# Splitting the short-convolution projections into gate-times-value and output-gate units and reordering them

A Trainium2 kernel in Tile, reviewed for correctness before it was run.

## The reference

~~~python
import math
import jax, jax.numpy as jnp
from jax import lax
import numpy as np
D_MODEL = 1024
BATCH = 1
SEQ = 512
DEPTH = 2
N_META = 16
N_A = DEPTH // 2
N_B = DEPTH - N_A
N_HEADS = 8
HEAD_DIM = D_MODEL // N_HEADS
D_FF = 2816
CONV_WIDTH = 3
BLOCK = 128
PAD = (-N_META) % BLOCK
LN_EPS = 1e-5
DEEPNORM_ALPHA = (2 * DEPTH) ** 0.25
DEEPNORM_BETA = (8 * DEPTH) ** -0.25
NEG_INF = -1e30
kernel_name = "yoco_shortconv_fox_macaron_deepnorm"
def layer_norm(x, g, b):
    xf = x.astype(jnp.float32)
    mu = jnp.mean(xf, axis=-1, keepdims=True)
    var = jnp.mean(jnp.square(xf - mu), axis=-1, keepdims=True)
    y = (xf - mu) * lax.rsqrt(var + LN_EPS) * g.astype(jnp.float32) + b.astype(jnp.float32)
    return y.astype(x.dtype)
def swiglu(x, wg, wu, wd):
    return (jax.nn.silu(x @ wg) * (x @ wu)) @ wd
def short_conv(x, w_in, w_conv, w_out):
    bgate, cgate, val = jnp.split(x @ w_in, 3, axis=-1)
    u = cgate * val
    y = lax.conv_general_dilated(
        u, w_conv[:, None, :].astype(u.dtype),
        window_strides=(1,), padding=[(CONV_WIDTH - 1, 0)],
        dimension_numbers=("NWC", "WIO", "NWC"),
        feature_group_count=D_MODEL)
    return (bgate * y) @ w_out
def shared_kv(h, kv_w, f_bias):
    bsz, L, _ = h.shape
    kvf = h @ kv_w
    k = kvf[..., :D_MODEL].reshape(bsz, L, N_HEADS, HEAD_DIM)
    v = kvf[..., D_MODEL:2 * D_MODEL].reshape(bsz, L, N_HEADS, HEAD_DIM)
    f_logit = (kvf[..., 2 * D_MODEL:] + f_bias).astype(jnp.float32)
    log_f = jax.nn.log_sigmoid(f_logit)
    pad4 = ((0, 0), (PAD, 0), (0, 0), (0, 0))
    k = jnp.pad(k, pad4).transpose(0, 2, 1, 3)
    v = jnp.pad(v, pad4).transpose(0, 2, 1, 3)
    log_f = jnp.pad(log_f, ((0, 0), (PAD, 0), (0, 0)))
    c = jnp.cumsum(log_f, axis=1).transpose(0, 2, 1)
    return k, v, c
def forgetting_attention(h, w_q, w_o, k, v, c):
    bsz, L, _ = h.shape
    Lp = L + PAD
    n_blocks = Lp // BLOCK
    scale = 1.0 / math.sqrt(HEAD_DIM)
    q = (h @ w_q).reshape(bsz, L, N_HEADS, HEAD_DIM)
    q = jnp.pad(q, ((0, 0), (PAD, 0), (0, 0), (0, 0))).transpose(0, 2, 1, 3)
    k_pos = jnp.arange(Lp)
    def one_block(i):
        start = i * BLOCK
        qb = lax.dynamic_slice_in_dim(q, start, BLOCK, axis=2)
        cq = lax.dynamic_slice_in_dim(c, start, BLOCK, axis=2)
        s = jnp.einsum("bhqd,bhkd->bhqk", qb, k).astype(jnp.float32) * scale
        s = s + cq[..., :, None] - c[..., None, :]
        q_pos = start + jnp.arange(BLOCK)
        mask = (k_pos[None, :] <= q_pos[:, None]) & (k_pos[None, :] >= PAD)
        s = jnp.where(mask, s, NEG_INF)
        p = jax.nn.softmax(s, axis=-1)
        return jnp.einsum("bhqk,bhkd->bhqd", p.astype(v.dtype), v)
    o = lax.map(one_block, jnp.arange(n_blocks))
    o = o.transpose(1, 0, 3, 2, 4).reshape(bsz, Lp, D_MODEL)[:, PAD:]
    return o @ w_o
def setup_inputs(seed: int = 0) -> dict:
    key = jax.random.key(seed)
    ks = jax.random.split(key, 20)
    f32 = jnp.float32
    def nrm(k, shape, scale):
        return jax.random.normal(k, shape, f32) * scale
    d_s = D_MODEL ** -0.5
    f_s = D_FF ** -0.5
    x = nrm(ks[0], (BATCH, SEQ, D_MODEL), 1.0)
    meta = nrm(ks[1], (N_META, D_MODEL), 1.0)
    ffn1_wg = nrm(ks[2], (DEPTH, D_MODEL, D_FF), d_s)
    ffn1_wu = nrm(ks[3], (DEPTH, D_MODEL, D_FF), d_s)
    ffn1_wd = nrm(ks[4], (DEPTH, D_FF, D_MODEL), f_s * DEEPNORM_BETA)
    ffn2_wg = nrm(ks[5], (DEPTH, D_MODEL, D_FF), d_s)
    ffn2_wu = nrm(ks[6], (DEPTH, D_MODEL, D_FF), d_s)
    ffn2_wd = nrm(ks[7], (DEPTH, D_FF, D_MODEL), f_s * DEEPNORM_BETA)
    ln_gain = 1.0 + nrm(ks[8], (DEPTH, 3, D_MODEL), 0.02)
    ln_bias = nrm(ks[9], (DEPTH, 3, D_MODEL), 0.02)
    conv_w_in = nrm(ks[10], (N_A, D_MODEL, 3 * D_MODEL), d_s)
    conv_w = nrm(ks[11], (N_A, CONV_WIDTH, D_MODEL), CONV_WIDTH ** -0.5)
    conv_w_out = nrm(ks[12], (N_A, D_MODEL, D_MODEL), d_s * DEEPNORM_BETA)
    w_k = nrm(ks[13], (D_MODEL, D_MODEL), d_s)
    w_v = nrm(ks[14], (D_MODEL, D_MODEL), d_s * DEEPNORM_BETA)
    w_f = nrm(ks[15], (D_MODEL, N_HEADS), d_s * 0.5)
    kv_w = jnp.concatenate([w_k, w_v, w_f], axis=1)
    f_bias = 3.0 + nrm(ks[16], (N_HEADS,), 0.5)
    attn_w_q = nrm(ks[17], (N_B, D_MODEL, D_MODEL), d_s)
    attn_w_o = nrm(ks[18], (N_B, D_MODEL, D_MODEL), d_s * DEEPNORM_BETA)
    return {"x": x, "meta": meta,
            "ffn1_wg": ffn1_wg, "ffn1_wu": ffn1_wu, "ffn1_wd": ffn1_wd,
            "ffn2_wg": ffn2_wg, "ffn2_wu": ffn2_wu, "ffn2_wd": ffn2_wd,
            "ln_gain": ln_gain, "ln_bias": ln_bias,
            "conv_w_in": conv_w_in, "conv_w": conv_w, "conv_w_out": conv_w_out,
            "kv_w": kv_w, "f_bias": f_bias,
            "attn_w_q": attn_w_q, "attn_w_o": attn_w_o}
def reference(x, meta, ffn1_wg, ffn1_wu, ffn1_wd, ffn2_wg, ffn2_wu, ffn2_wd,
              ln_gain, ln_bias, conv_w_in, conv_w, conv_w_out, kv_w, f_bias,
              attn_w_q, attn_w_o):
    bsz = x.shape[0]
    h = jnp.concatenate(
        [jnp.broadcast_to(meta.astype(x.dtype)[None], (bsz, N_META, D_MODEL)), x], axis=1)
    k_sh = v_sh = c_sh = None
    for l in range(DEPTH):
        h = layer_norm(DEEPNORM_ALPHA * h + 0.5 * swiglu(h, ffn1_wg[l], ffn1_wu[l], ffn1_wd[l]),
                       ln_gain[l, 0], ln_bias[l, 0])
        if l < N_A:
            mix = short_conv(h, conv_w_in[l], conv_w[l], conv_w_out[l])
        else:
            j = l - N_A
            mix = forgetting_attention(h, attn_w_q[j], attn_w_o[j], k_sh, v_sh, c_sh)
        h = layer_norm(DEEPNORM_ALPHA * h + mix, ln_gain[l, 1], ln_bias[l, 1])
        h = layer_norm(DEEPNORM_ALPHA * h + 0.5 * swiglu(h, ffn2_wg[l], ffn2_wu[l], ffn2_wd[l]),
                       ln_gain[l, 2], ln_bias[l, 2])
        if l == N_A - 1:
            k_sh, v_sh, c_sh = shared_kv(h, kv_w, f_bias)
    return h[:, N_META:]
_drawn_inputs = setup_inputs
def setup_inputs(seed=0):
    import zlib
    import numpy as np
    out = dict(_drawn_inputs(seed))
    spreads = {}
    factors = {'meta': 10.935, 'f_bias': 26.624, 'attn_w_q': 2.986}
    for name, (base, spread) in spreads.items():
        noise = np.random.default_rng([zlib.crc32(name.encode()), seed]).standard_normal(out[name].shape)
        drawn = base * np.exp(spread * noise) if base else spread * noise
        out[name] = __import__('jax').numpy.asarray(drawn.astype(out[name].dtype))
    for name, factor in factors.items():
        out[name] = (out[name] * factor).astype(out[name].dtype)
    return out
~~~

## The kernel before

This version deadlocked:

~~~text
DeadlockException: Deadlock detected!
Tile wh_4429 (needed by I-4431, InstTensorCopy from kernel.py::96) is waiting for a slot of tag 'wh' (without tag= or offset=, a tile's tag is its name) of pool 'wp' (bufs=5); all of that tag's slots are held by wh_4405, wh_4409, wh_4415, wh_4419, wh_4425.
Tile raw_4848 (needed by I-4849, InstDMACopy from kernel.py::109) is waiting for a slot of tag 'raw' (without tag= or offset=, a tile's tag is its name) of pool 'rawp' (bufs=3); all of that tag's slots are held by raw_4423, raw_4828, raw_4838.
If the tiles on a line above must be live at the same time, raise bufs= for their tag or give some of them another tag.
  line 830, in kernel: with _tile.TileContext(nc) as tc:
~~~

~~~python
import math
from contextlib import ExitStack
import concourse.bass as bass
import concourse.tile as tile
from concourse import mybir
from concourse.masks import make_identity
from concourse._compat import with_exitstack
F32 = mybir.dt.float32
F32R = mybir.dt.float32r
I32 = mybir.dt.int32
AF = mybir.ActivationFunctionType
ALU = mybir.AluOpType
AX = mybir.AxisListType
PSUM = bass.MemoryType.PSUM
DRAM = bass.MemoryType.DRAM
P = 128
D = 1024
KD = D // P
S = 512
M = 16
T = S + M
FF = 2816
NF = FF // P
H = 8
DEPTH = 2
ALPHA = (2 * DEPTH) ** 0.25
EPS = 1e-5
NEG = -1e30
QSCALE = 1.0 / math.sqrt(P)
CHUNKS = ((0, 6), (6, 6), (12, 6), (18, 4))
LEAD = 3
LAG = (6, 20)
AHEAD = 3
SPAN = (((0, 264), (264, 264)), ((16, 256), (272, 256), (16, 512)))
HW = 264
KH = KD // 2
@with_exitstack
def trunk_kernel(
    ctx: ExitStack,
    tc: tile.TileContext,
    x, meta,
    ffn1_wg, ffn1_wu, ffn1_wd, ffn2_wg, ffn2_wu, ffn2_wd,
    ln_gain, ln_bias, conv_w_in, conv_w, conv_w_out, kv_w, f_bias,
    attn_w_q, attn_w_o, out,
):
    nc = tc.nc
    cpool = ctx.enter_context(tc.tile_pool(name="cpool", bufs=1))
    act = ctx.enter_context(tc.tile_pool(name="act", bufs=1))
    xp = ctx.enter_context(tc.tile_pool(name="xp", bufs=14))
    hid = ctx.enter_context(tc.tile_pool(name="hid", bufs=12))
    rawp = ctx.enter_context(tc.tile_pool(name="rawp", bufs=3))
    wp = ctx.enter_context(tc.tile_pool(name="wp", bufs=5))
    gup = ctx.enter_context(tc.tile_pool(name="gup", bufs=8))
    nrm = ctx.enter_context(tc.tile_pool(name="nrm", bufs=1))
    tiny = ctx.enter_context(tc.tile_pool(name="tiny", bufs=2))
    dram = ctx.enter_context(tc.tile_pool(name="dram", bufs=1, space=DRAM))
    psp = ctx.enter_context(tc.tile_pool(name="psp", bufs=8, space=PSUM))
    def psum(name):
        return psp.tile([P, 512], F32, tag="ps", name=name)
    def htile(name, dtype=F32R):
        return hid.tile([P, T], dtype, tag="h", name=name)
    def gtile(name, n=T, dtype=F32):
        return gup.tile([P, T + 2], dtype, tag="g", name=name)[:, :n]
    def xtile(name, dtype=F32R):
        return xp.tile([P, KH, HW], dtype, tag="x", name=name)
    ident = cpool.tile([P, P], F32, name="ident")
    make_identity(nc, ident)
    ones_pre = cpool.tile([P, P], F32R, name="ones_pre")
    nc.gpsimd.memset(ones_pre.bitcast(F32), 1.0 / P)
    ones_all = cpool.tile([P, P], F32, name="ones_all")
    nc.gpsimd.memset(ones_all, 1.0 / D)
    tri = cpool.tile([P, P], F32, name="tri")
    nc.gpsimd.memset(tri, 0.0)
    nc.gpsimd.affine_select(
        out=tri, in_=tri, compare_op=ALU.is_ge, fill=NEG, base=0,
        pattern=[[-1, P]], channel_multiplier=1,
    )
    vecs = cpool.tile([P, 120], F32, name="vecs")
    fbias = cpool.tile([H, 1], F32, name="fbias")
    cqT = cpool.tile([P, 4, H], F32, name="cqT")
    y = act.tile([P, KD, T], F32, name="y")
    k_dram = dram.tile([H, P, T], F32, name="k_dram")
    v_dram = dram.tile([H, P, 5 * P], F32, name="v_dram")
    c_dram = dram.tile([H, T], F32, name="c_dram")
    def cols(t, h, layer):
        o, w = SPAN[layer][h]
        return t[:, :, o:o + w]
    def split_w(src, shape):
        n = math.prod(shape)
        wh = wp.tile([P, KD * P], F32R, tag="wh", name="wh")
        wl = wp.tile([P, KD * P], F32R, tag="wl", name="wl")
        if len(shape) == 3:
            a, b = (t[:, :n].rearrange("p (j k n) -> p j k n", j=shape[0], k=shape[1]) for t in (wh, wl))
        else:
            a, b = (t[:, :n].rearrange("p (k n) -> p k n", k=shape[0]) for t in (wh, wl))
        nc.scalar.copy(a, src)
        nc.vector.tensor_tensor(b, src, a.bitcast(F32), ALU.subtract)
        return a, b
    class Weights:
        def __init__(self, w_ap, r0, kn, c0, n):
            self.a, self.r0, self.kn, self.c0, self.n = w_ap, r0, kn, c0, n
            self.raw, self.got = {}, {}
        def load(self, m):
            g = m // 2
            if g not in self.raw:
                raw = rawp.tile([P, KD, 256], F32, tag="raw", name="raw")
                self.raw[g] = raw
                c = self.c0 + g * 256
                nc.sync.dma_start(
                    raw[:, :self.kn, :],
                    self.a[self.r0:self.r0 + self.kn * P, c:c + 256].rearrange("(k p) n -> p k n", p=P))
            return self.raw[g]
        def __call__(self, m):
            if m not in self.got:
                raw = self.load(m)
                g = m - m % 2
                if self.kn <= KH:
                    src = raw[:, :self.kn, :].rearrange("p k (j n) -> p j k n", j=2)
                    wh, wl = split_w(src, (2, self.kn, P))
                    for j in range(2):
                        self.got[g + j] = wh[:, j], wl[:, j]
                else:
                    for j in range(2):
                        self.got[g + j] = split_w(
                            raw[:, :self.kn, j * P:(j + 1) * P], (self.kn, P))
            return self.got[m]
    class Quads:
        def __init__(self, aps):
            self.aps, self.raws, self.got = aps, {}, {}
        def load(self, half):
            if half not in self.raws:
                raw = rawp.tile([P, KD, 256], F32, tag="raw", name="raw")
                raw = raw.rearrange("p (j k) n -> p j k n", j=2)
                self.raws[half] = raw
                for j, a in enumerate(self.aps):
                    nc.sync.dma_start(
                        raw[:, j], a[half * KH * P:(half + 1) * KH * P, :].rearrange(
                            "(k p) n -> p k n", p=P))
            return self.raws[half]
        def part(self, m, half):
            return self.load(half)[:, :, :, m * P:(m + 1) * P]
        def sums(self):
            if "s" in self.got:
                return
            s = wp.tile([P, KD * P], F32, tag="ws", bufs=1, name="s")
            s = s.rearrange("p (j k n) -> p j k n", j=2, k=KH)
            self.got["s"] = s
            a11, a21, a22 = self.part(0, 0), self.part(1, 0), self.part(1, 1)
            nc.vector.tensor_tensor(s, a21, a22, ALU.add)
            nc.vector.tensor_tensor(a21, a11, a21, ALU.add)
            nc.vector.tensor_tensor(a11, a11, s, ALU.add)
        def __call__(self, name):
            if name not in self.got:
                if name[0] == "s":
                    self.sums()
                if name == "s4":
                    a12 = self.part(0, 1)
                    nc.vector.tensor_tensor(a12, a12, self.part(0, 0), ALU.add)
                src = {"a11": lambda: self.part(0, 0), "a12": lambda: self.part(0, 1),
                       "a22": lambda: self.part(1, 1), "s1": lambda: self.got["s"],
                       "s2": lambda: self.part(0, 0), "s3": lambda: self.part(1, 0),
                       "s4": lambda: self.part(0, 1)}[name]()
                self.got[name] = split_w(src, (2, KH, P))
            return self.got[name]
    waiting = []
    def later(n, fn):
        waiting.append([n, fn])
    def tick():
        for entry in waiting:
            entry[0] -= 1
        due = [fn for n, fn in waiting if n <= 0]
        waiting[:] = [entry for entry in waiting if entry[0] > 0]
        for fn in due:
            fn()
    def flush():
        while waiting:
            tick()
    def gemms(jobs, ks, start=True, stop=True, chained=False):
        for k in ks:
            for ps, (wh, wl), (rh, rl) in jobs:
                for j, (a, b) in enumerate(((wl, rh), (wh, rl), (wh, rh))):
                    nc.tensor.matmul(
                        ps, lhsT=a[:, k, :], rhs=b(k),
                        start=start and k == ks[0] and j == 0,
                        stop=stop and k == ks[-1] and j == 2, skip_group_check=chained)
                tick()
    def run(units):
        gemms([job for jobs, _ in units for job in jobs], range(KD))
        for _, finish in units:
            finish()
    def split_x(dst_h, dst_l, src32):
        nc.scalar.copy(dst_h, src32)
        nc.vector.tensor_tensor(dst_l, src32, dst_h.bitcast(F32), ALU.subtract)
    class Plain:
        def __init__(self, layer):
            self.layer = layer
            self.q = {}
        def made(self, h, m):
            w = SPAN[self.layer][h][1]
            yv = cols(y, h, self.layer)
            key = (m // KH, h)
            if key not in self.q:
                self.q[key] = xtile("xh"), xtile("xl")
            a, b = self.q[key]
            k = m % KH
            split_x(a[:, k:k + 2, :w], b[:, k:k + 2, :w], yv[:, m:m + 2, :])
        def operands(self, h):
            w = SPAN[self.layer][h][1]
            return tuple(
                (lambda k, i=i: self.q[k // KH, h][i][:, k % KH, :w]) for i in range(2))
    class Mixed:
        def __init__(self, layer):
            self.layer = layer
            self.w = SPAN[layer][0][1]
            self.q = {}
            self.done = set()
        def tiles(self, name, k):
            if name not in self.q:
                self.q[name] = xtile("xh"), xtile("xl")
            return tuple(t[:, k:k + 2, :self.w] for t in self.q[name])
        def made(self, h, m):
            yv = [cols(y, i, self.layer) for i in range(2)]
            b = lambda i, j: yv[j][:, i * KH + m % KH:i * KH + m % KH + 2, :]
            k = m % KH
            if h == 0 and m < KH:
                a, c = self.tiles("n11", k)
                nc.scalar.mul(a, b(0, 0), -1.0)
                nc.vector.scalar_tensor_tensor(
                    c, b(0, 0), -1.0, a.bitcast(F32), ALU.mult, ALU.subtract)
            elif h == 0:
                split_x(*self.tiles("b21", k), b(1, 0))
            self.done.add((h, m))
            if h == 0 or not {(1, k), (1, k + KH)} <= self.done:
                return
            w = self.w
            sub = lambda t, p, q: nc.vector.tensor_tensor(t, p, q, ALU.subtract)
            new = lambda n: gtile(n, 2 * w).rearrange("p (k c) -> p k c", k=2)
            t1, t3, t2 = new("t1"), new("t3"), new("t2")
            sub(t1, b(0, 0), b(0, 1))
            split_x(*self.tiles("t1", k), t1)
            sub(t3, b(0, 1), b(1, 1))
            sub(t2, b(0, 0), t3)
            split_x(*self.tiles("t2", k), t2)
            split_x(*self.tiles("t3", k), t3)
            t4 = new("t4")
            sub(t4, b(1, 0), t2)
            split_x(*self.tiles("t4", k), t4)
            split_x(*self.tiles("b22", k), b(1, 1))
        def __getitem__(self, name):
            a, b = self.q[name]
            return (lambda k: a[:, k, :self.w]), (lambda k: b[:, k, :self.w])
    def rsqrt(v, r, a):
        nc.vector.tensor_scalar(
            r.bitcast(I32), v.bitcast(I32), -0.5, 1597463007.0, ALU.mult, ALU.add)
        nc.vector.tensor_tensor(a, r, r, ALU.mult)
        nc.vector.scalar_tensor_tensor(a, a, -0.1875, v, ALU.mult, ALU.mult)
        nc.vector.scalar_tensor_tensor(r, a, 0.5625, r, ALU.add, ALU.mult)
        nc.vector.scalar_tensor_tensor(a, r, 64.0 / 9, r, ALU.mult, ALU.mult)
        nc.vector.tensor_tensor(v, v, a, ALU.mult)
        nc.vector.scalar_tensor_tensor(a, v, -10.0 / 3, v, ALU.add, ALU.mult)
        nc.vector.scalar_tensor_tensor(r, a, 5.0, r, ALU.add, ALU.mult)
    class Norm:
        def __init__(self, layer, i, eps, to):
            self.layer, self.i, self.eps, self.to = layer, i, eps, to
            self.s1, self.s2, self.early = {}, {}, {}
        def tmp(self, h, tag, bufs=2):
            w = SPAN[self.layer][h][1]
            return nrm.tile([P, HW], F32, tag=tag, bufs=bufs, name=tag)[:, :w]
        def pre(self, h, scale):
            yv = cols(y, h, self.layer)
            w = yv.shape[2]
            first = nrm.tile([P, HW], F32R, tag="first", bufs=1, name="first")[:, :w]
            nc.scalar.copy(first, yv[:, 0, :])
            def shift():
                pc = psum("pc")[:, :w]
                nc.tensor.matmul(pc, lhsT=ones_pre, rhs=first, start=True, stop=True)
                if scale is None:
                    cb = pc.unsqueeze(1).broadcast_to([P, KD, w])
                    nc.vector.tensor_tensor(yv, yv, cb, ALU.subtract)
                else:
                    cb = pc.unsqueeze(1).broadcast_to([P, KD - 1, w])
                    nc.vector.tensor_tensor(yv[:, 0, :], yv[:, 0, :], pc, ALU.subtract)
                    nc.vector.scalar_tensor_tensor(
                        yv[:, 1:, :], yv[:, 1:, :], scale, cb, ALU.mult, ALU.subtract)
                self.s2[h] = self.tmp(h, "s2")
                nc.scalar.activation(self.s2[h], yv[:, 0, :], AF.Square)
                for m in self.early.pop(h, ()):
                    self.add(h, m)
            later(6, shift)
        def add(self, h, m):
            if h not in self.s2:
                self.early.setdefault(h, []).append(m)
                return
            yv = cols(y, h, self.layer)
            if m == 1:
                self.s1[h] = self.tmp(h, "s1")
            sq = self.tmp(h, "sq", 2)
            nc.scalar.activation(sq, yv[:, m, :], AF.Square)
            nc.gpsimd.tensor_tensor(
                self.s1[h], yv[:, 0, :] if m == 1 else self.s1[h], yv[:, m, :], ALU.add)
            nc.gpsimd.tensor_tensor(self.s2[h], self.s2[h], sq, ALU.add)
        def post(self, h):
            yv = cols(y, h, self.layer)
            w = yv.shape[2]
            pd, pv = psum("pd")[:, :w], psum("pv")[:, :w]
            nc.tensor.matmul(pd, lhsT=ones_all, rhs=self.s1[h], start=True, stop=True)
            nc.tensor.matmul(pv, lhsT=ones_all, rhs=self.s2[h], start=True, stop=True)
            v = self.tmp(h, "v", 1)
            nc.scalar.activation(v, pd, AF.Square)
            nc.vector.scalar_tensor_tensor(v, pv, self.eps, v, ALU.add, ALU.subtract)
            r, a = self.tmp(h, "r", 1), self.tmp(h, "a", 1)
            rsqrt(v, r, a)
            b = self.tmp(h, "b", 1)
            nc.vector.scalar_tensor_tensor(b, pd, -1.0, r, ALU.mult, ALU.mult)
            rb, bb = (t.unsqueeze(1).broadcast_to([P, 2, w]) for t in (r, b))
            for m in (0, KH, 2, KH + 2):
                ym = yv[:, m:m + 2, :]
                nc.vector.tensor_tensor(ym, ym, rb, ALU.mult)
                nc.vector.tensor_tensor(ym, ym, bb, ALU.add)
                for j in range(m, m + 2):
                    c = self.i * KD + j
                    nc.scalar.activation(
                        yv[:, j, :], yv[:, j, :], AF.Identity,
                        scale=vecs[:, c:c + 1], bias=vecs[:, 48 + c:49 + c])
                self.to.made(h, m)
    def lagged(n, head, layer, group=1, tail=0):
        seq = [[(m, h) for m in range(g, min(g + group, head))]
               for h in range(2) for g in range(0, head, group)]
        for m in range(head, n):
            seq += [[(m, 0)], [(m, 1)]] if layer == 0 or m >= n - tail else [[(m, 2)]]
        return seq
    def down(layer, w, kn, operands, first, norm, scale, opened=None):
        if norm:
            seq = [(m, h) for g in (range(LEAD), range(LEAD, KD)) for h in range(2) for m in g]
        else:
            seq = [mh for g in lagged(KD, 0, layer) for mh in g]
        if opened:
            seq = [(0, 1), (0, 0), (1, 1)] + [mh for mh in seq if mh not in ((0, 1), (0, 0), (1, 1))]
        for m, h in seq:
            yv = cols(y, h, layer)
            if opened and (m, h) in opened:
                ps = opened[m, h]
                gemms([(ps, w(m), operands(h))], [kn - 1], start=False)
            else:
                ps = psum("pd_")[:, :yv.shape[2]]
                gemms([(ps, w(m), operands(h))], range(kn))
            if first and not (norm and m > 0):
                nc.vector.scalar_tensor_tensor(yv[:, m, :], yv[:, m, :], scale, ps, ALU.mult, ALU.add)
            else:
                nc.vector.tensor_tensor(yv[:, m, :], yv[:, m, :], ps, ALU.add)
            if norm:
                if m == 0:
                    norm.pre(h, scale if first else None)
                else:
                    norm.add(h, m)
                if m == KD - 1:
                    later(LAG[h], lambda h=h: norm.post(h))
    class Unit:
        def __init__(self, quads, xs, outs):
            self.quads, self.xs, self.w = quads, xs, xs.w
            self.outs = outs
            self.t = {}
        def bank(self, name):
            self.t[name] = [psum(f"p{name}{j}")[:, :self.w] for j in range(2)]
        def product(self, bank, left, right, start):
            if start:
                self.bank(bank)
            wh, wl = self.quads(left)
            for j in range(2):
                gemms([(self.t[bank][j], (wh[:, j], wl[:, j]), self.xs[right])], range(KH),
                      start=start, chained=True)
        def out(self, j, m, h):
            if (j, m) not in self.t:
                self.t[j, m] = self.outs[j](m)
            o, w = h * self.w, self.w
            return self.t[j, m][:, o:o + w]
        def p1(self):
            self.product("b", "a11", "n11", True)
            for j in range(2):
                nc.scalar.copy(self.out(j, 0, 0), self.t["b"][j])
        def p2(self):
            self.product("a", "a12", "b21", True)
            for j in range(2):
                o = self.out(j, 0, 0)
                nc.vector.tensor_tensor(o, self.t["a"][j], o, ALU.subtract)
        def p5(self):
            self.product("c", "s1", "t1", True)
        def p6(self):
            self.product("b", "s2", "t2", False)
            for j in range(2):
                nc.scalar.copy(self.out(j, 0, 1), self.t["b"][j])
        def p7(self):
            self.product("b", "s3", "t3", False)
            for j in range(2):
                o = self.out(j, 1, 1)
                nc.scalar.copy(o, self.t["b"][j])
                nc.vector.tensor_tensor(o, o, self.t["c"][j], ALU.subtract)
        def p4(self):
            self.product("b", "a22", "t4", False)
        def p3(self):
            self.product("c", "s4", "b22", False)
            for j in range(2):
                o = self.out(j, 0, 1)
                nc.vector.tensor_tensor(o, self.t["c"][j], o, ALU.subtract)
    def run_units(units, finish, after=None):
        units[0].p1()
        units[0].p2()
        for i, u in enumerate(units):
            nxt = units[i + 1] if i + 1 < len(units) else None
            if i == 0 and nxt:
                nxt.p1()
            u.p5()
            u.p6()
            if i == 0 or not nxt:
                u.p7()
            else:
                u.p7()
                nxt.p1()
            u.p4()
            u.p3()
            finish(i, u)
            if after:
                after(i)
            if nxt:
                nxt.p2()
    def ffn(layer, wg, wu, wd, ln, xs, to, last=None):
        norm = Norm(layer, ln, 4 * EPS, to) if not last else None
        o0, w = SPAN[xs.layer][0][0], xs.w
        for c, (f0, fn) in enumerate(CHUNKS):
            hh, hl = {}, {}
            def finish(i, u, hh=hh, hl=hl):
                g = [u.t[0, m] for m in range(2)]
                v = [u.t[1, m] for m in range(2)]
                for m in (1, 0):
                    j = 2 * i + m
                    hh[j], hl[j] = htile("hh"), htile("hl")
                    if m == 1:
                        nc.scalar.activation(g[1][:, :w], u.t["b"][0], AF.Silu)
                        nc.scalar.activation(g[1][:, w:2 * w], g[1][:, w:2 * w], AF.Silu)
                        nc.vector.tensor_tensor(g[1][:, :w], g[1][:, :w], u.t["b"][1], ALU.mult)
                        nc.vector.tensor_tensor(
                            g[1][:, w:2 * w], g[1][:, w:2 * w], v[1][:, w:2 * w], ALU.mult)
                    else:
                        nc.scalar.activation(g[0][:, :2 * w], g[0][:, :2 * w], AF.Silu)
                        nc.vector.tensor_tensor(
                            g[0][:, :2 * w], g[0][:, :2 * w], v[0][:, :2 * w], ALU.mult)
                    split_x(hh[j][:, o0:o0 + 2 * w], hl[j][:, o0:o0 + 2 * w], g[m][:, :2 * w])
            units = []
            for i in range(fn // 2):
                c0 = (f0 + 2 * i) * P
                units.append(Unit(
                    Quads([a[:, c0:c0 + 256] for a in (wg, wu)]), xs,
                    [lambda m: gtile("g"), lambda m: gtile("u")]))
            run_units(units, finish)
            def operands(h, hh=hh, hl=hl):
                o, w = SPAN[layer][h]
                return (lambda k: hh[k][:, o:o + w]), (lambda k: hl[k][:, o:o + w])
            wts = Weights(wd, f0 * P, fn, 0, KD)
            if last and c == len(CHUNKS) - 1:
                last(wts, fn, operands)
                return
            down(layer, wts, fn, operands, c == 0,
                 norm if c == len(CHUNKS) - 1 else None, 2 * ALPHA)
    ctx.enter_context(tc.manual_schedule(engines={mybir.EngineType.PE}))
    xs0 = Mixed(0)
    half = D // 2
    rows = ((0, P), (P, 120), (248, P), (376, P), (504, 8))
    mt = [htile("mt", F32)[:M, :half] for _ in range(2)]
    for j in range(2):
        nc.sync.dma_start(mt[j], meta[:, j * half:(j + 1) * half])
    xt = []
    for r0, n in rows:
        xt.append([htile("xt", F32)[:n, :half] for _ in range(2)])
        for j in range(2):
            nc.sync.dma_start(xt[-1][j], x[0, r0:r0 + n, j * half:(j + 1) * half])
    vr = gtile("vr", P)[:120]
    nc.gpsimd.dma_start(vr[0:48, :], ln_gain.rearrange("l i (m p) -> (l i m) p", p=P))
    nc.gpsimd.dma_start(vr[48:96, :], ln_bias.rearrange("l i (m p) -> (l i m) p", p=P))
    nc.gpsimd.dma_start(vr[96:120, :], conv_w[0].rearrange("j (m p) -> (j m) p", p=P))
    nc.gpsimd.dma_start(fbias, f_bias.unsqueeze(1))
    def turn_x(h):
        c0, w = SPAN[0][h]
        for m0 in (0, KH, 2, KH + 2):
            for m in (m0, m0 + 1):
                ps = psum("pt")
                parts = [(mt, M)] if h == 0 else []
                parts += [(xt[i], rows[i][1]) for i in ((0, 1) if h == 0 else (2, 3, 4))]
                o = 0
                for src, n in parts:
                    nc.tensor.transpose(
                        out=ps[:, o:o + n], in_=src[m // KH][:, (m % KH) * P:(m % KH + 1) * P],
                        identity=ident[:n, :n])
                    o += n
                nc.scalar.copy(y[:, m, c0:c0 + w], ps[:, :w])
            xs0.made(h, m0)
    def turn_vecs():
        ps = psum("pvec")
        nc.tensor.transpose(out=ps[:, :120], in_=vr, identity=ident[:120, :120])
        nc.vector.tensor_copy(vecs, ps[:, :120])
    turn_x(0)
    turn_x(1)
    later(8 * KD, turn_vecs)
    xc = Plain(0)
    ffn(0, ffn1_wg[0], ffn1_wu[0], ffn1_wd[0], 0, xs0, xc)
    w_in = [Weights(conv_w_in[0], 0, KD, j * D, KD) for j in range(3)]
    zh, zl = {}, {}
    us = {}
    def ztile(d, i, name):
        if i not in d:
            if i < 6:
                d[i] = htile(name)
            else:
                t = xtile(name).rearrange("p k c -> p (k c)")
                d[6], d[7] = t[:, :T], t[:, T:2 * T]
        return d[i]
    def conv_unit(i, h):
        o, w = SPAN[0][h]
        pc, pv, pb = (psum(n)[:, :w] for n in ("pcc", "pcv", "pcb"))
        def finish():
            if h == 0:
                us[i] = gtile("us", T + 2)
                nc.gpsimd.memset(us[i][:, 0:2], 0.0)
            u = us[i]
            cs = gtile("cs", w)
            nc.scalar.copy(cs, pc)
            nc.vector.tensor_tensor(u[:, 2 + o:2 + o + w], cs, pv, ALU.mult)
            tap = lambda j: vecs[:, 96 + j * KD + i:96 + j * KD + i + 1]
            z = gtile("z", w)
            nc.scalar.mul(z, u[:, o:o + w], tap(0))
            for j in (1, 2):
                nc.vector.scalar_tensor_tensor(
                    z, u[:, o + j:o + j + w], tap(j), z, ALU.mult, ALU.add)
            nc.vector.tensor_tensor(z, z, pb, ALU.mult)
            split_x(ztile(zh, i, "zh")[:, o:o + w], ztile(zl, i, "zl")[:, o:o + w], z)
        xo = xc.operands(h)
        return [(pc, w_in[1](i), xo), (pv, w_in[2](i), xo), (pb, w_in[0](i), xo)], finish
    for group in lagged(KD, 2, 0):
        run([conv_unit(i, h) for i, h in group])
    def z_operands(h):
        o, w = SPAN[0][h]
        return (lambda k: zh[k][:, o:o + w]), (lambda k: zl[k][:, o:o + w])
    xs1 = Mixed(0)
    down(0, Weights(conv_w_out[0], 0, KD, 0, KD), KD, z_operands, True,
         Norm(0, 1, EPS, xs1), ALPHA)
    xs2 = Mixed(0)
    ffn(0, ffn2_wg[0], ffn2_wu[0], ffn2_wd[0], 2, xs1, xs2)
    def turn_v(head, vT):
        vk, vm = gtile("vk", 4 * P), tiny.tile([M, P], F32, tag="vm", name="vm")
        pt = psum("pvt")
        for t in range(4):
            nc.tensor.transpose(
                out=pt[:, t * P:(t + 1) * P], in_=vT[:, t * P:(t + 1) * P], identity=ident)
        nc.vector.tensor_copy(vk, pt)
        pm = psum("pvm")
        nc.tensor.transpose(out=pm[:M, :P], in_=vT[:, 4 * P:T], identity=ident)
        nc.vector.tensor_copy(vm, pm[:M, :P])
        nc.gpsimd.dma_start(
            v_dram[head, :, 0:4 * P].rearrange("p (t d) -> p t d", d=P),
            vk.rearrange("p (t d) -> p t d", d=P))
        nc.gpsimd.dma_start(v_dram[head, 0:M, 4 * P:5 * P], vm)
    def kv_done(i, u):
        for j in range(2):
            nc.scalar.copy(u.out(j, 1, 0), u.t["b"][j])
        for m in range(2):
            head = 2 * i + m
            nc.gpsimd.dma_start(k_dram[head], u.t[0, m])
            later(KD, lambda head=head, vT=u.t[1, m]: turn_v(head, vT))
    c_keep = nrm.tile([H, T], F32, name="c_keep")
    def gates(i):
        if i != 1:
            return
        fr = tiny.tile([P, KD, H], F32, tag="fr", bufs=1, name="fr")
        nc.gpsimd.dma_start(fr, kv_w[:, 2 * D:2 * D + H].rearrange("(k p) n -> p k n", p=P))
        fh = wp.tile([P, KD * P], F32R, tag="wh", name="fh").rearrange("p (k n) -> p k n", k=KD)
        fl = wp.tile([P, KD * P], F32R, tag="wl", name="fl").rearrange("p (k n) -> p k n", k=KD)
        nc.gpsimd.memset(fh.bitcast(F32), 0.0)
        nc.gpsimd.memset(fl.bitcast(F32), 0.0)
        fn = wp.tile([P, KD * P], F32R, tag="wh", name="fn").rearrange("p (k n) -> p k n", k=KD)
        fm = wp.tile([P, KD * P], F32R, tag="wl", name="fm").rearrange("p (k n) -> p k n", k=KD)
        nc.gpsimd.memset(fn.bitcast(F32), 0.0)
        nc.gpsimd.memset(fm.bitcast(F32), 0.0)
        nc.vector.tensor_copy(fh[:, :, 0:H], fr)
        nc.vector.tensor_tensor(fl[:, :, 0:H], fr, fh[:, :, 0:H].bitcast(F32), ALU.subtract)
        nc.vector.tensor_scalar(fn[:, :, 0:H], fh[:, :, 0:H].bitcast(F32), -1.0, None, ALU.mult)
        nc.vector.tensor_scalar(fm[:, :, 0:H], fl[:, :, 0:H].bitcast(F32), -1.0, None, ALU.mult)
        z, e, q, q2, acc = (gtile(n)[:H] for n in ("z", "e", "q", "q2", "acc"))
        low = lambda a, b: (a[:, :KH], b[:, :KH])
        high = lambda a, b: (a[:, KH:], b[:, KH:])
        for h, parts in enumerate((
                ((low(fn, fm), "n11"), (high(fh, fl), "b21")),
                ((low(fh, fl), "t3"), (low(fh, fl), "b22"), (high(fh, fl), "b22")))):
            o, w = SPAN[0][h]
            ps = psum("pf")[:, :w]
            for n, (wt, name) in enumerate(parts):
                gemms([(ps, wt, xs2[name])], range(KH), start=n == 0, stop=n == len(parts) - 1)
            nc.vector.tensor_scalar(z[:, o:o + w], ps[:H, :], fbias, None, ALU.add)
        nc.scalar.activation(e, z, AF.Abs)
        nc.scalar.activation(e, e, AF.Exp, scale=-1.0)
        nc.vector.tensor_scalar(q, e, 2.0, None, ALU.add)
        nc.vector.reciprocal(q, q)
        nc.vector.tensor_tensor(q, q, e, ALU.mult)
        nc.vector.tensor_tensor(q2, q, q, ALU.mult)
        nc.vector.tensor_scalar(acc, q2, 1.0 / 17, None, ALU.mult)
        for n in (15, 13, 11, 9, 7, 5, 3):
            nc.vector.scalar_tensor_tensor(acc, acc, 1.0 / n, q2, ALU.add, ALU.mult)
        nc.vector.scalar_tensor_tensor(acc, acc, 1.0, q, ALU.add, ALU.mult)
        nc.vector.tensor_scalar(z, z, 0.0, None, ALU.min)
        nc.vector.scalar_tensor_tensor(z, acc, -2.0, z, ALU.mult, ALU.add)
        nc.vector.memset(e, 1.0)
        nc.vector.tensor_tensor_scan(c_keep, e, z, 0.0, ALU.mult, ALU.add)
        nc.gpsimd.dma_start(c_dram, c_keep)
    kv_units = []
    for i in range(H // 2):
        kv_units.append(Unit(
            Quads([kv_w[:, j * D + i * 256:j * D + (i + 1) * 256] for j in range(2)]), xs2,
            [lambda m: htile("kT", F32), lambda m: htile("vT", F32)]))
    run_units(kv_units, kv_done, gates)
    def turn_c():
        for t in range(4):
            pt = psum("pct")
            nc.tensor.transpose(
                out=pt[:, :H], in_=c_keep[:, M + t * P:M + (t + 1) * P], identity=ident[:H, :H])
            nc.vector.tensor_copy(cqT[:, t, :], pt[:, :H])
    later(20 * KD, turn_c)
    xq = Plain(1)
    ffn(1, ffn1_wg[1], ffn1_wu[1], ffn1_wd[1], 3, xs2, xq)
    opened = {}
    o_w = Weights(attn_w_o[0], 0, KD, 0, KD)
    q_w = Weights(attn_w_q[0], 0, KD, 0, H)
    qs, kts, vts, cks, ss, pTs, oh, ol = ({} for _ in range(8))
    def fetch(head):
        kts[head] = gtile("kt")
        nc.sync.dma_start(kts[head], k_dram[head])
        vt, v4 = gtile("vt", 4 * P), tiny.tile([M, P], F32, tag="v4", bufs=3, name="v4")
        vts[head] = vt, v4
        nc.sync.dma_start(
            vt.rearrange("p (t d) -> p t d", d=P),
            v_dram[head, :, 0:4 * P].rearrange("p (t d) -> p t d", d=P))
        nc.sync.dma_start(v4, v_dram[head, 0:M, 4 * P:5 * P])
        cks[head] = gtile("ck")
        nc.sync.dma_start(cks[head], c_dram[head:head + 1, :].broadcast_to([P, T]))
    def project(heads, parts):
        def unit(head, part):
            o, w = SPAN[1][part]
            ps = psum("pq")[:, :w]
            def finish():
                if part == 0:
                    qs[head] = htile("q", F32)
                nc.scalar.mul(qs[head][:, o:o + w], ps, QSCALE)
            return [(ps, q_w(head), xq.operands(part))], finish
        run([unit(head, part) for head in heads for part in parts])
    def scores(head):
        q, kt, ck = qs[head], kts[head], cks[head]
        ss[head] = []
        big, small = (xtile(n, F32).rearrange("p k c -> p (k c)") for n in ("sb", "sa"))
        place = (small[:, 0:144], small[:, 144:416], big[:, 0:400], big[:, 400:928])
        for t in range(4):
            n = M + (t + 1) * P
            s = place[t]
            for a, b in ((0, n),) if n <= 512 else ((0, 272), (272, n)):
                ps = psum("psc")[:, :b - a]
                nc.tensor.matmul(
                    ps, lhsT=q[:, M + t * P:M + (t + 1) * P], rhs=kt[:, a:b],
                    start=True, stop=True)
                nc.vector.scalar_tensor_tensor(
                    s[:, a:b], ps, cqT[:, t, head:head + 1], ck[:, a:b],
                    ALU.add, ALU.subtract)
            dg = s[:, n - P:n]
            nc.vector.tensor_tensor(dg, dg, tri, ALU.add)
            mx = tiny.tile([P, 1], F32, tag="mx", bufs=4, name="mx")
            nc.vector.tensor_reduce(mx, s, AX.X, ALU.max, negate=True)
            sm = tiny.tile([P, 1], F32, tag="sm", bufs=4, name="sm")
            nc.scalar.activation(s, s, AF.Exp, bias=mx, accum_out=sm)
            nc.vector.reciprocal(sm, sm)
            nc.vector.tensor_scalar_mul(s, s, sm)
            ss[head].append(s)
    def turn(head):
        pT = [wp.tile([P, KD * P], F32, tag=tag, name="pT").rearrange("p (j q) -> p j q", j=2)
              for tag in ("wh", "wl")]
        for j in range(1, 4):
            nc.gpsimd.memset(pT[j // 2][:, j % 2, j * P - M:j * P], 0.0)
        pE = tiny.tile([M, M], F32, tag="pE", bufs=2, name="pE")
        pm = psum("ppm")
        for t, s in enumerate(ss.pop(head)):
            n = (t + 1) * P
            pt = psum("ppt")
            for j in range(t + 1):
                nc.tensor.transpose(
                    out=pt[:, j * P:(j + 1) * P], in_=s[:, j * P:(j + 1) * P],
                    identity=ident)
            for b in range(0, t + 1, 2):
                c = min(2, t + 1 - b)
                nc.scalar.copy(
                    pT[b // 2][:, 0:c, t * P:n],
                    pt[:, b * P:(b + c) * P].rearrange("p (j q) -> p j q", q=P))
            nc.tensor.transpose(out=pm[:M, t * P:n], in_=s[:, n:n + M], identity=ident)
        for t in range(4):
            q = slice((t + 1) * P - M, (t + 1) * P)
            rest = pE if t == 3 else pT[(t + 1) // 2][:M, (t + 1) % 2, q]
            nc.vector.tensor_copy(rest, pm[:M, q])
        pTs[head] = pT, pE
    def otile(d, head, name):
        if head not in d:
            if head < 4:
                d[head] = htile(name)
            else:
                t = xtile(name).rearrange("p k c -> p (k c)")
                d[head], d[head + 1] = t[:, :T], t[:, T:2 * T]
        return d[head]
    def mix(head):
        (pT, pE), (vt, v4) = pTs.pop(head), vts[head]
        po = psum("po")
        for j in range(4):
            q0 = max(0, j * P - M)
            nc.tensor.matmul(
                po[:, q0:S], lhsT=vt[:, j * P:(j + 1) * P], rhs=pT[j // 2][:, j % 2, q0:S],
                start=j == 0, stop=False)
        nc.tensor.matmul(po[:, S - M:S], lhsT=v4, rhs=pE, start=False, stop=True)
        split_x(otile(oh, head, "oh")[:, M:], otile(ol, head, "ol")[:, M:], po)
    def o_operands(h):
        o, w = SPAN[1][h]
        return (lambda k: oh[k][:, o:o + w]), (lambda k: ol[k][:, o:o + w])
    def ahead(ks):
        for m in range(AHEAD):
            if ks[0] == 0:
                opened[m, 0] = psum("po_")[:, :SPAN[1][0][1]]
            gemms([(opened[m, 0], o_w(m), o_operands(0))], ks, start=ks[0] == 0, stop=False)
    def step(head):
        if 0 <= head - 2:
            turn(head - 2)
        if head < H:
            if head + 1 < H:
                fetch(head + 1)
            scores(head)
        if 0 <= head - 2:
            mix(head - 2)
    fetch(0)
    project(range(3), [0])
    project(range(3, 6), [0])
    project(range(3), [1])
    q_w(6)
    step(0)
    for head in range(3, 6):
        project([head], [1])
        step(head - 2)
    project([6], [0, 1])
    for m in range(AHEAD):
        o_w(m)
    step(4)
    project([7], [0, 1])
    step(5)
    ahead(range(3))
    step(6)
    ahead([3])
    step(7)
    ahead([4])
    turn(6)
    ahead([5])
    mix(6)
    turn(7)
    ahead([6])
    mix(7)
    xs3 = Mixed(1)
    down(1, o_w, KD, o_operands, True, Norm(1, 4, EPS, xs3), ALPHA, opened)
    def last(w, kn, operands):
        gain, bias = (
            xtile(n, F32).rearrange("p k c -> p (k c)")[:, :D] for n in ("gain", "bias"))
        nc.gpsimd.dma_start(gain, ln_gain[1, 2:3, :].broadcast_to([P, D]))
        nc.gpsimd.dma_start(bias, ln_bias[1, 2:3, :].broadcast_to([P, D]))
        for h in range(2):
            yv = cols(y, h, 1)
            pt = {}
            st = tiny.tile([P, 2, 2, 6], F32, tag="st", name="st")
            def turn(m, yv=yv, pt=pt, st=st):
                g = m // 4
                for t in range(2):
                    if m % 4 == 0:
                        pt[t, g] = psum("pout")
                    nc.tensor.transpose(
                        out=pt[t, g][:, (m % 4) * P:(m % 4 + 1) * P],
                        in_=yv[:, m, t * P:(t + 1) * P], identity=ident)
                    if m % 4 == 3:
                        nc.vector.bn_stats(out=st[:, t, g, :], in_=pt[t, g])
            def finish(h=h, pt=pt, st=st):
                mv = tiny.tile([P, 2, 2], F32, tag="mv", name="mv")
                for t in range(2):
                    nc.vector.bn_aggr(out=mv[:, t, :], in_=st[:, t, :, :])
                v, r, a = (tiny.tile([P, 2], F32, tag=n, name=n) for n in "vra")
                nc.vector.tensor_scalar(v, mv[:, :, 1], 4 * EPS, None, ALU.add)
                rsqrt(v, r, a)
                for t in range(2):
                    for g in range(2):
                        o = gtile("o", 512)
                        c = slice(g * 512, (g + 1) * 512)
                        nc.vector.scalar_tensor_tensor(
                            o, pt[t, g], mv[:, t, 0:1], gain[:, c], ALU.subtract, ALU.mult)
                        nc.vector.scalar_tensor_tensor(
                            o, o, r[:, t:t + 1], bias[:, c], ALU.mult, ALU.add)
                        r0 = (2 * h + t) * P
                        nc.sync.dma_start(out[0, r0:r0 + P, c], o)
            for m in range(KD):
                ps = psum("pd_")[:, :yv.shape[2]]
                gemms([(ps, w(m), operands(h))], range(kn))
                nc.vector.tensor_tensor(yv[:, m, :], yv[:, m, :], ps, ALU.add)
                later(4 + kn * max(0, 3 - m) * h, lambda m=m, turn=turn: turn(m))
            later(KD // 2, finish)
        flush()
    ffn(1, ffn2_wg[1], ffn2_wu[1], ffn2_wd[1], 5, xs3, None, last=last)
_INS = [
    "x", "meta", "ffn1_wg", "ffn1_wu", "ffn1_wd", "ffn2_wg", "ffn2_wu", "ffn2_wd",
    "ln_gain", "ln_bias", "conv_w_in", "conv_w", "conv_w_out", "kv_w", "f_bias",
    "attn_w_q", "attn_w_o",
]
_OUTS = [((1, 512, 1024), "float32")]
def kernel(**inputs):
    import numpy as _np
    import concourse.bacc as _bacc
    import concourse.tile as _tile
    from concourse import mybir as _mybir
    from concourse.bass_utils import run_bass_kernel_spmd as _run
    nc = _bacc.Bacc("TRN2", target_bir_lowering=False, num_devices=1)
    arrays, args = {}, []
    for name in _INS:
        a = _np.ascontiguousarray(inputs[name])
        arrays[f"in_{name}_dram"] = a
        args.append(nc.dram_tensor(f"in_{name}_dram", a.shape, _mybir.dt.from_np(a.dtype), kind="ExternalInput").ap())
    for i, (shape, dtype) in enumerate(_OUTS):
        dt = _mybir.dt.from_np(_np.dtype(dtype))
        args.append(nc.dram_tensor(f"out_{i}_dram", shape, dt, kind="ExternalOutput").ap())
    with _tile.TileContext(nc) as tc:
        trunk_kernel(tc, *args)
    r = _run(nc, [arrays], core_ids=[0])
    got = tuple(r.results[0][f"out_{i}_dram"] for i in range(len(_OUTS)))
    return got[0]
~~~

## The change

The convolution stage took three projections per channel block as one unit, and its opening order kept six split weight tiles alive in a pool of five. The change splits the unit in two. `conv_u` forms the gated value `u`, and `conv_b` applies the three taps and the output gate. The first two channel blocks run in a hand-written order, so that the first block's `u` weights retire before the sixth weight tile is needed. Later blocks run both halves together, one column half at a time.

~~~diff
--- before.py
+++ after.py
@@ -512,31 +512,41 @@
             else:
                 t = xtile(name).rearrange("p k c -> p (k c)")
                 d[6], d[7] = t[:, :T], t[:, T:2 * T]
         return d[i]
-    def conv_unit(i, h):
+    def conv_u(i, h):
         o, w = SPAN[0][h]
-        pc, pv, pb = (psum(n)[:, :w] for n in ("pcc", "pcv", "pcb"))
+        pc, pv = (psum(n)[:, :w] for n in ("pcc", "pcv"))
         def finish():
             if h == 0:
                 us[i] = gtile("us", T + 2)
                 nc.gpsimd.memset(us[i][:, 0:2], 0.0)
-            u = us[i]
             cs = gtile("cs", w)
             nc.scalar.copy(cs, pc)
-            nc.vector.tensor_tensor(u[:, 2 + o:2 + o + w], cs, pv, ALU.mult)
+            nc.vector.tensor_tensor(us[i][:, 2 + o:2 + o + w], cs, pv, ALU.mult)
+        xo = xc.operands(h)
+        return [(pc, w_in[1](i), xo), (pv, w_in[2](i), xo)], finish
+    def conv_b(i, h):
+        o, w = SPAN[0][h]
+        pb = psum("pcb")[:, :w]
+        def finish():
+            u = us[i]
             tap = lambda j: vecs[:, 96 + j * KD + i:96 + j * KD + i + 1]
             z = gtile("z", w)
             nc.scalar.mul(z, u[:, o:o + w], tap(0))
             for j in (1, 2):
                 nc.vector.scalar_tensor_tensor(
                     z, u[:, o + j:o + j + w], tap(j), z, ALU.mult, ALU.add)
             nc.vector.tensor_tensor(z, z, pb, ALU.mult)
             split_x(ztile(zh, i, "zh")[:, o:o + w], ztile(zl, i, "zl")[:, o:o + w], z)
-        xo = xc.operands(h)
-        return [(pc, w_in[1](i), xo), (pv, w_in[2](i), xo), (pb, w_in[0](i), xo)], finish
-    for group in lagged(KD, 2, 0):
-        run([conv_unit(i, h) for i, h in group])
+        return [(pb, w_in[0](i), xc.operands(h))], finish
+    for part, i, h in (
+            (conv_u, 0, 0), (conv_u, 1, 0), (conv_b, 0, 0), (conv_u, 0, 1), (conv_b, 0, 1),
+            (conv_u, 1, 1), (conv_b, 1, 0), (conv_b, 1, 1)):
+        run([part(i, h)])
+    for i in range(2, KD):
+        for h in range(2):
+            run([conv_u(i, h), conv_b(i, h)])
     def z_operands(h):
         o, w = SPAN[0][h]
         return (lambda k: zh[k][:, o:o + w]), (lambda k: zl[k][:, o:o + w])
     xs1 = Mixed(0)
~~~

## The check

The check is the build for the chip, then a run in the instruction-level simulator with its race detector on. The run must end, and the outputs must be finite and agree with the reference within bounds. The ways it can end:

A. it passes
B. a data race: two accesses to the same memory (SBUF, PSUM or DRAM) that nothing orders, a PSUM bank conflict among them
C. a semaphore race: a wait that different increments can meet, or an increment or clear that is not ordered with a wait and can change what the wait sees
D. deadlock or hang: instructions wait on each other for ever, whether the build finds the cycle, the simulator stops, or the run times out
E. NaN or inf turns up in an output or on the way
F. wrong values: finite, but they differ from the reference by more than the check allows
G. a read of memory that was never written or still holds another tile's data, or an access out of bounds
H. the build refuses the kernel: no space, an operand or instruction that the hardware rules do not allow, or a check of the builder such as low-precision accumulation
I. the chip stops the program with an error

## The review, before the run

**Changed region, weight slots.** `wp` has `bufs=5` for each of `wh` and `wl`. `w_in` has `kn=8 > KH`, so each call on a new pair makes two `wh` and two `wl` tiles.
- `conv_u(0,0)` creates four: projections 1 and 2, blocks 0 and 1.
- `conv_b(0,0)` creates the fifth (projection 0, block 0) and asks for a sixth (projection 0, block 1).
- The sixth is first needed by `conv_b(1,0)`. Before that, `conv_u(0,1)` finishes with two block-0 tiles and frees their slots. Safe.
- For `i >= 2`, a pair needs three tiles now and holds two for the odd block. That is five, and the sixth follows the even block's second half. Safe.

**Raw slots.** Three raws are needed. The third is held only until the sixth split, which no longer depends on later PE work. Safe.

**Trace order.** `norm.post(1)` fires 20 ticks after the last down projection, inside `conv_u(1,0)` (ticks 17 to 32). `xc.operands(1)` is first evaluated after 40 ticks, so its dictionary entries exist. Safe.

**Data flow of `us`.** `conv_b(i,h)` reads columns `o` to `o+w+2`. They come from the memset and from `conv_u(i,0)` for `h=0`, and also from `conv_u(i,1)` for `h=1`. Every `conv_b` is traced after the `conv_u` it needs, and `run` calls finishes in list order. `us[i]` is looked up inside `finish`. Safe.

**Other pools here.**
- PSUM: at most three banks per run plus `pd` and `pv`, out of eight.
- `g`: two `us` tiles plus short-lived `cs` and `z`, out of eight.
- `h`: twelve z tiles, after eight from the FFN retire.
- `x`: eight for `xc` plus two for z, out of fourteen.

**Other users of five weight slots.** The earlier build stopped in the convolution, so later stages have not been shown to schedule.
- FFN and KV units use each split tile in one product. Safe.
- `gates` holds two `wh` and two `wl`. Safe.
- `down` with `conv_w_out`: `LEAD=3` leaves blocks 3 to 7 live while column half 1 runs, exactly five. Safe.

**Query projections: least trust.** `q_w = Weights(attn_w_q[0], 0, KD, 0, H)` also has `kn=8`, so each head needs its own `wh` and `wl`. The traced order is:
- `project(range(3), [0])` makes q0 to q3 and uses q0, q1, q2.
- `project(range(3, 6), [0])` uses q3 and needs q4 and q5.
- `project(range(3), [1])` uses q0, q1, q2 for the last time.

During the second call q0, q1, q2 still have readers ahead, and q3, q4, q5 are all operands now. That is six live tiles against five slots. `gemms` loops over jobs inside `k`, so head 5 is needed at the first `k`. The copy into q5 waits for a slot held by q0 to q4. The first three are freed only by `project(range(3), [1])`. Heads 3 and 4 are read again in `project([head], [1])`, later still.

`tc.manual_schedule(engines={mybir.EngineType.PE})` keeps PE in traced order, so the third call cannot pass the second. The earlier failure confirms this: it had the same shape, six tiles with the releasing matmuls behind the waiting one. `wl` runs short in the same way. Nothing in the change touches this stage or `bufs=5`.

**Races.** Tile generates the semaphores and orders bank accesses, and the change adds no manual synchronisation.

**Numerics.** The taps, gate product and split are the same operations as before. The two-term float32r split is unchanged.

**Space.** Pool sizes are unchanged. A tally gives about 208,000 bytes per partition against roughly 212,992 usable. A sixth slot for both tags would add 8,192 bytes and overflow.

Chances: A 4%, B 1%, C 0.5%, D 90%, E 0.5%, F 2%, G 0.5%, H 1%, I 0.5%.

Forecast: D.

## The result

The version deadlocked.

~~~text
DeadlockException: Deadlock detected!
Tile v4_16139 (needed by I-16141, InstDMACopy from kernel.py::649) is waiting for a slot of tag 'v4' (without tag= or offset=, a tile's tag is its name) of pool 'tiny' (bufs=3); all of that tag's slots are held by v4_15611, v4_15946, v4_16025.
Tile ck_16028 (needed by I-16029, InstDMACopy from kernel.py::651) is waiting for a slot of tag 'g' of pool 'gup' (bufs=8); all of that tag's slots are held by ck_15614, ck_15949, kt_15608, kt_15943, kt_16022, vt_15610, vt_15945, vt_16024.
Tile wh_15772 (needed by I-15774, InstTensorCopy from kernel.py::96) is waiting for a slot of tag 'wh' (without tag= or offset=, a tile's tag is its name) of pool 'wp' (bufs=5); all of that tag's slots are held by wh_15619, wh_15623, wh_15631, wh_15635, wh_15768.
Tile raw_16386 (needed by I-16387, InstDMACopy from kernel.py::109) is waiting for a slot of tag 'raw' (without tag= or offset=, a tile's tag is its name) of pool 'rawp' (bufs=3); all of that tag's slots are held by raw_15766, raw_15933, raw_16376.
If the tiles on a line above must be live at the same time, raise bufs= for their tag or give some of them another tag.
  line 840, in kernel: with _tile.TileContext(nc) as tc:
~~~

## The repair

A later version passed the same check. Against the failing version:

~~~diff
--- before.py
+++ after.py
@@ -120,9 +120,8 @@
                     for j in range(2):
                         self.got[g + j] = wh[:, j], wl[:, j]
                 else:
-                    for j in range(2):
-                        self.got[g + j] = split_w(
-                            raw[:, :self.kn, j * P:(j + 1) * P], (self.kn, P))
+                    self.got[m] = split_w(
+                        raw[:, :self.kn, (m - g) * P:(m - g + 1) * P], (self.kn, P))
             return self.got[m]
     class Quads:
         def __init__(self, aps):
@@ -641,7 +640,7 @@
     def fetch(head):
         kts[head] = gtile("kt")
         nc.sync.dma_start(kts[head], k_dram[head])
-        vt, v4 = gtile("vt", 4 * P), tiny.tile([M, P], F32, tag="v4", bufs=3, name="v4")
+        vt, v4 = gtile("vt", 4 * P), tiny.tile([M, P], F32, tag="v4", bufs=4, name="v4")
         vts[head] = vt, v4
         nc.sync.dma_start(
             vt.rearrange("p (t d) -> p t d", d=P),
@@ -746,14 +745,14 @@
             mix(head - 2)
     fetch(0)
     project(range(3), [0])
-    project(range(3, 6), [0])
+    project(range(3, 5), [0])
     project(range(3), [1])
-    q_w(6)
+    q_w(5)
     step(0)
-    for head in range(3, 6):
-        project([head], [1])
-        step(head - 2)
-    project([6], [0, 1])
+    for head in range(3, 7):
+        project([head], [1] if head < 5 else [0, 1])
+        if head < 6:
+            step(head - 2)
     for m in range(AHEAD):
         o_w(m)
     step(4)
~~~

## Which parts matter

Each of these was run through the same check:

- only the part of the repair at lines 123 to 125 (from `for j in range(2):`) of the failing version: deadlocked, as before
- only the part of the repair at lines 644 to 644 (from `vt, v4 = gtile("vt", 4 * P), tiny.tile([M, P], F32, tag="v4", bufs=3, `) of the failing version: deadlocked, as before
- only the part of the repair at lines 749 to 756 (from `project(range(3, 6), [0])`) of the failing version: deadlocked, as before
- the repair without its part at lines 123 to 125 (from `for j in range(2):`) of the failing version: deadlocked, as before
- the repair without its part at lines 644 to 644 (from `vt, v4 = gtile("vt", 4 * P), tiny.tile([M, P], F32, tag="v4", bufs=3, `) of the failing version: passed the check
- the repair without its part at lines 749 to 756 (from `project(range(3, 6), [0])`) of the failing version: deadlocked, as before

## Why

**The fault.** `wp` has `bufs=5`, and six `wh` tiles must be live at once in the query projections. The loop `for j in range(2):` in `Weights.__call__` splits both heads of a pair. The tile numbers fit the code order:

- `project(range(3), [0])` makes wh_15619 and wh_15623 (heads 0, 1), then wh_15631 and wh_15635 (heads 2, 3).
- `project(range(3, 6), [0])` makes raw_15766 and, from it, wh_15768 (head 4) and wh_15772 (head 5).
- `project(range(3), [1])` comes next and holds the last reads of heads 0 to 2. Heads 3 and 4 are read once more in the loop over `range(3, 6)`.

The holders, heads 0 to 4, were written before the waiter, head 5. PE keeps code order through `tc.manual_schedule(engines={mybir.EngineType.PE})`. In `gemms` the jobs run inside `k`, so head 5 is needed at the first `k` of the second call. PE therefore stops there. The reads that would free heads 0 to 2 lie behind it in the third call.

**The other three lines of the message follow from this.**
- raw_15766 cannot retire while head 5's copy has not read it.
- raw_15933 (heads 6, 7) and raw_16376 fit the next two loads. The waiter raw_16386 is ten numbers after raw_16376, the spacing of one pair's load and splits, which fits the second `o_w` pair.
- The `g` holders are the `kt` and `vt` of heads 0 to 2 and two `ck`. Their readers, `scores` and `mix`, are traced after the stalled projection. ck_16028 is head 2's, and v4_16139 fits the next fetch, head 3's.

The convolution rewrite did its job: no tile of that stage is in the new message. The stage that failed was untouched by the change.

**The repair.** Two parts are needed together: each alone deadlocked, and the repair without either deadlocked. The messages of those runs are not printed, so the mechanisms below are counted from the code.

- `project(range(3, 5), [0])` removes head 5 from the second call. Heads 0 to 4 fill exactly five slots, and the third call can free three of them before head 5 is used.
- Splitting only `self.got[m]` does not cure the first place alone: heads 0 to 5 are still six.
- The order change alone leaves a second overrun. `project([6], [0, 1])` also splits head 7, and the three `o_w(m)` calls split blocks 0 to 3. That is five tiles, held until `project([7], [0, 1])` or later. `step(4)` comes before that call, and its `turn(2)` needs a sixth `wh` for `pT`, which `mix(2)` reads on PE. With one split per call only three `o_w` blocks are live there, head 7 is not yet split, and `pT` fits.

Both parts cure the cause: they lower the number of live tiles, and `bufs=5` stays.

The `v4` change from three to four buffers is not needed for the cure. The repair passed without it, and that change alone deadlocked.

**Not settled.** Whether a sixth `wh` and `wl` slot would fit and suffice: not run. The place where each partial repair stopped is inferred.

## On a chip

This version never reaches a chip, because the exception is raised at the build, on the `with _tile.TileContext(nc) as tc:` line. If the same order and five slots were forced through by hand, PE would wait on a split that waits on later PE reads; the Trainium skill's page "Debugging Trainium Hangs" gives an unsatisfiable set of waits as a usual cause of a hang. That is argued from the code and the page, not run.

## The review in hindsight

The review named the fault and the letter. The deciding step was to leave the changed lines and count the other users of the five slots: "That is six live tiles against five slots." It then placed the releasing call behind the waiting one and used the fixed PE order to show that it could not move ahead. The tile numbers match its count of heads 0 to 5.

One gap does not change the forecast. The review stopped at the first overrun and did not count on to `step(4)`. There head 7 and `o_w` blocks 0 to 3 fill all five slots just before `turn(2)` asks for `pT`. Writing the live `wh` tiles beside each call down to `project([7], [0, 1])` would have shown it. It matters for a fix, since the reordering alone still deadlocked.

"`wl` runs short in the same way" is true as a count, but `wl` is not in the message. The subtract that first writes `wl` reads the stalled copy's result, so it is not yet ready to ask for a slot.

## What to carry to other kernels

When a change cures a slot deadlock in one stage, count the live tiles of the same tag in every later stage before trusting the kernel: the next overrun may only have been hidden. Where one engine keeps code order, find the last reader of each holder and check that at least one holder's last reader comes before the first use of the waiting tile. A helper that splits a whole pair on first use holds a slot for the partner until the partner's own last use. In a message with several waiting tags, find the wait that stalls the ordered engine first: raising `v4` alone here still deadlocked.
